# A change to a kernel

A Trainium2 kernel in raw Bass. Each change is traced through the code before it is run; then its result is given, and at the end why.

## The inputs

From the reference program:

~~~python
D_MODEL = 1024
BATCH = 1
SEQ = 256
DEPTH = 1
N_MEM = 256
SSD_EXPAND = 2
D_INNER = SSD_EXPAND * D_MODEL
SSD_HEAD_DIM = 64
SSD_HEADS = D_INNER // SSD_HEAD_DIM
SSD_GROUPS = 4
SSD_STATE = 128
CONV_WIDTH = 4
SSD_CHUNK = 128
XBC_DIM = D_INNER + 2 * SSD_GROUPS * SSD_STATE
MLA_HEADS = 16
QK_NOPE_DIM = 64
QK_ROPE_DIM = 32
QK_HEAD_DIM = QK_NOPE_DIM + QK_ROPE_DIM
V_HEAD_DIM = 64
Q_LORA_RANK = 384
KV_LORA_RANK = 256
ROPE_THETA = 10000.0
Q_BLOCK = 128
XA_HEADS = 4
XA_HEAD_DIM = D_MODEL // XA_HEADS
N_EXPERT_GROUPS = 4
EXPERTS_PER_GROUP = 8
N_EXPERTS = N_EXPERT_GROUPS * EXPERTS_PER_GROUP
TOP_K = 2
D_EXPERT = 256
RMS_EPS = 1e-6
IN_SPLITS = (D_INNER, XBC_DIM, SSD_HEADS, Q_LORA_RANK, KV_LORA_RANK, QK_ROPE_DIM, D_MODEL, D_MODEL)
IN_PROJ_DIM = D_INNER + XBC_DIM + SSD_HEADS + Q_LORA_RANK + KV_LORA_RANK + QK_ROPE_DIM + 2 * D_MODEL
PLE_DIM = 256
MIX_WIDTH = D_MODEL
HG_WIDTH = D_MODEL // 2
HG_HEADS = 4
HG_DK = HG_WIDTH // HG_HEADS
HG_CHUNK = 64
def setup_inputs(seed=0):
    out = dict(first_inputs(seed))
    for name, value in second_inputs(seed + 1).items():
        if name != "x":
            out[name + "_2"] = value
    return out
def setup_inputs(seed=0):
    import zlib
    import numpy as np
    out = dict(_drawn_inputs(seed))
    spreads = {}
    factors = {'ssd_norm': 3.183,
     'q_a_norm': 8.0,
     'kv_a_norm': 4.364,
     'norm_xattn': 5.792,
     'norm_mem': 3.575,
     'b_router_group': 22.523,
     'b_router_expert': 25.839,
     'hg_out_norm_2': 2.814,
     'norm_moe': 6.75,
     'sb_out_norm_2': 2.807}
    for name, (base, spread) in spreads.items():
        noise = np.random.default_rng([zlib.crc32(name.encode()), seed]).standard_normal(out[name].shape)
        drawn = base * np.exp(spread * noise) if base else spread * noise
        out[name] = jnp.asarray(drawn.astype(out[name].dtype))
    for name, factor in factors.items():
        out[name] = (out[name] * factor).astype(out[name].dtype)
    return out
~~~

## The kernel

This version passes the check below. Parts that the changes do not touch are left out, as marked.

~~~python
import numpy as np
import concourse.bass as bass
from concourse import mybir
F32 = mybir.dt.float32
F32R = mybir.dt.float32r
I32 = mybir.dt.int32
U8 = mybir.dt.uint8
ALU = mybir.AluOpType
ACT = mybir.ActivationFunctionType
AX = mybir.AxisListType
KB = 1024
NEG = -1.0e30
EPS = 1e-6
NRAW = 4
PIECE = 2048
# ... lines 16 to 24 left out
    def did(self, name, *label, by=1):
        self.count[name] = self.count.get(name, 0) + by
        if label:
            self.value[label] = name, self.count[name]
        return self.sem(name), by
# ... lines 30 to 39 left out
    def wait_ge(self, sem, n):
        if sem is None:
            assert isinstance(self.e, Idle), n
            return
        key = sem.name
        if self.done.get(key, 0) < n:
            self.done[key] = n
            self.e.wait_ge(sem, n)
# ... lines 48 to 67 left out
    def take(self, *use, among=(0, 1, 2, 3, 4, 5, 6, 7)):
        i = self.turn.get(among, 0)
        self.turn[among] = i + 1
        b = among[i % len(among)]
        n = self.uses.get(b, 0)
        self.uses[b] = n + 1
        self.of[use] = b
        self.marks.value["emptied", *use] = f"{self.name}{b}", n + 1
        return self.tiles[b], (self.marks.sem(f"{self.name}{b}"), n)
    def ps(self, *use):
        return self.tiles[self.of[use]]
    def emptied(self, *use):
        return self.marks.did(f"{self.name}{self.of[use]}")
# ... lines 81 to 169 left out
def build(nc, I, out, parts, vectors):
# ... lines 171 to 181 left out
    hi = [sb(f"whi{i}", [128, PIECE], F32R) for i in range(3)]
    lo = [sb(f"wlo{i}", [128, PIECE], F32R) for i in range(3)]
# ... lines 184 to 188 left out
    T8, T8b = sb("T8", [128, 8, 256], F32), sb("T8b", [128, 8, 256], F32)
    cst_at = at[0]
    cst, ones = sb("cst", [128, 896], F32), sb("ones", [128, 128], F32)
# ... lines 192 to 213 left out
    did, at_, now = marks.did, marks.at, marks.now
    bank, sbank, dbank, tbank, ebank = (Banks(marks, psum, n) for n in ("bank", "sbank", "dbank", "tbank", "ebank"))
# ... lines 216 to 225 left out
    first = {name: p[0] for name, p in place.items()}
    moe0, moe1 = first["e_gate"], first["hz"]
    expert = {(n, e): i for n in ("gate", "up", "down") for e, i in enumerate(place["e_" + n])}
    ffn = {(n, c): i for n in ("gate", "up", "down") for c, i in enumerate(place["f_" + n])}
# ... lines 230 to 326 left out
    sq, sk = R("sq", [128, 4, 256], F32, 16 * KB), R("sk", [128, 4, 256], F32, 20 * KB)
# ... lines 328 to 333 left out
    XP, r1 = R("XP", [128, 8, 256], F32, 0), R("r1", [128, 256], F32, 74 * KB)
# ... lines 335 to 337 left out
    Sps = [six(T8b), R("Sp1", [128, 4, 384], F32, 34 * KB)[:, :, :]]
    MIh, MIl = R("MIh", [128, 8, 256], F32R, 62 * KB), R("MIl", [128, 8, 256], F32R, 0)
    mx = R("mx", [128, 8, 256], F32, 48 * KB)
# ... lines 341 to 343 left out
    fah = [R(f"ffnah{j}", [128, 2, 256], F32R, (44 + 2 * j) * KB) for j in range(2)]
    fal = [R(f"ffnal{j}", [128, 2, 256], F32R, (48 + 2 * j) * KB) for j in range(2)]
    sqb, pp = R("sqb", [128, 8, 256], F32, 40 * KB), R("pp", [128, 8, 256], F32, 0)
    ff, pg = R("ff", [128, 8, 256], F32, 52 * KB), R("pg", [128, 8, 256], F32, 60 * KB)
    id4 = ident.unsqueeze(1).broadcast_to([128, 4, 128])
    nqk4 = n_qk.unsqueeze(1).broadcast_to([128, 4, 128])
    SC = 96.0 ** -0.5
    ru2 = ru[:, :].unsqueeze(1).broadcast_to([128, 2, 256])
    rh2 = rs[:, 256:512].unsqueeze(1).broadcast_to([128, 2, 256])
# ... lines 353 to 358 stand in the diff
            for k in range(kt):
                if ready is not None:
                    w.wait_ge(*ready(k))
                pe.matmul(ps, h(k), xh(k), start=start and k == 0, stop=False, skip_group_check=loose)
                pe.matmul(ps, h(k), xl(k), start=False, stop=False, skip_group_check=loose)
                t = pe.matmul(ps, l(k), xh(k), start=False, stop=stop and k == kt - 1, skip_group_check=loose)
            return t
        def chunk(name, c, xh, xl, kt, ready, nt=2, banks=bank, among=(0, 1, 2, 3, 4, 5, 6, 7), between=None):
            i = first[name] + c
            h, l = split_of(i)
            ps, free = banks.take(name, c, among=among)
            w.wait_ge(*free)
            w.wait_ge(*at_("split", i))
            for j in range(nt):
                if j and between is not None:
                    between()
                t = triple(ps[:, 256 * j:256 * j + 256], lambda k: h[:, k, 128 * j:128 * j + 128], lambda k: l[:, k, 128 * j:128 * j + 128],
                           lambda k: xh[:, k, :], lambda k: xl[:, k, :], kt, ready)
            t.then_inc(*did("w_used", "used", i))
        def chunks_late(name, cs, xh, xl, kt, ready, late):
            pss = {}
            for part in (range(late), range(late, kt)):
                for c in cs:
# ... lines 382 to 387 left out
                    for j in range(2):
                        d, f = pss[c][:, 256 * j:256 * j + 256], slice(128 * j, 128 * j + 128)
                        for k in part:
                            w.wait_ge(*ready(k))
# ... lines 392 to 396 left out
        def chunk_tok(name, c, xh, xl, kt, ready, banks=bank):
            i = first[name] + c
            h, l = split_of(i)
            ps, free = banks.take(name, c)
            w.wait_ge(*free)
            w.wait_ge(*at_("split", i))
            for j in range(2):
                t = triple(ps[:, 256 * j:256 * j + 256], lambda k: xh[:, k, 128 * j:128 * j + 128], lambda k: xl[:, k, 128 * j:128 * j + 128],
                           lambda k: h[:, k, :], lambda k: l[:, k, :], kt, ready)
            t.then_inc(*did("w_used", "used", i))
        def norm_sum(nm, nt, ng=1, banks=bank):
            ps, free = banks.take(nm, "ms")
            v = T8[:, 0:ng * nt, :].rearrange("p (g k) n -> p g k n", g=ng)
            m = nt if nt % 2 else 1
            w.wait_ge(*free)
            w.wait_ge(*at_(nm, "squares"))
# ... lines 413 to 421 stand in the diff
                w.wait_ge(*ready(k))
                for j in range(2):
                    t = pe.matmul(ps[:, 256 * j:256 * j + 256], wt[:, k, 128 * j:128 * j + 128], x[:, k, :],
                                  start=n == j == 0, stop=n == 7, skip_group_check=True)
            t.then_inc(*did("w_used", "used", i))
        def row_sum(nm, ps, acc):
            w.wait_ge(*at_(nm, "acc"))
            for h in range(2):
                t = pe.matmul(ps, ones[:, :], acc[:, h, :], start=h == 0, stop=h == 1)
            return t
        w.wait_ge(*at_("ones"))
        def u_ready(k):
            return at_("n_mix", "lo", k // 2)
        def slim(i, ps):
            wt = plain_of(i)
            w.wait_ge(*at_("loaded", i))
            for k in range(8):
                w.wait_ge(*at_("n_mix", "x", k))
                t = pe.matmul(ps, wt[:, k, :], XP[:, k, :], start=k == 0, stop=k == 7)
            t.then_inc(*did("w_used", "used", i))
        ps, free = bank.take("dt")
        slim(first["dt"], ps[:, 0:256])
        ps, free = bank.take("n_mix", "ms")
        row_sum("n_mix", ps[:, 0:256], T8).then_inc(*did("norm_pe", "n_mix", "ms"))
        for c in range(2):
            chunk_plain(first["lora"] + c, XP, lambda k: at_("n_mix", "x", k), "lora", c, banks=bank)
        ps, free = bank.take("ckv_kpe")
        w.wait_ge(*free)
        for j, name in enumerate(("ckv", "kpe")):
            slim(first[name], ps[:, 256 * j:256 * j + 256])
        ps, free = bank.take("dtk")
# ... lines 453 to 510 left out
        for _ in side:
# ... lines 512 to 522 left out
        for q in range(4):
# ... lines 524 to 528 left out
            w.wait_ge(*at_("n_qa", "lo", 0))
# ... lines 530 to 542 left out
        for q in range(2):
            i = first["kv_b"] + q
            h, l = split_of(i)
            w.wait_ge(*at_("n_ckv", "lo", 0))
# ... lines 547 to 685 left out
        lg_ps, free = bank.take("lg")
# ... lines 687 to 696 left out
        ps, free = bank.take("n_moe", "ms")
        w.wait_ge(*free)
        w.wait_ge(*at_("n_moe", "acc"))
# ... lines 700 to 702 left out
        t.then_inc(*did("norm_pe", "n_moe", "ms"))
# ... lines 704 to 711 left out
        ps, free = bank.take("count")
# ... lines 713 to 717 left out
        ps, free = bank.take("rank")
# ... lines 719 to 740 left out
        def pre2_sum():
# ... lines 742 to 744 left out
            row_sum("n_pre2", ps[:, 256:512], sqb).then_inc(*did("norm_pe", "n_pre2", "ms"))
# ... lines 746 to 748 left out
        ps, free = ebank.take("rcol")
# ... lines 750 to 753 left out
        t.then_inc(*did("norm_pe", "n_pre2", "turned"))
# ... lines 755 to 794 left out
        def stick_z(g):
            w.wait_ge(*at_("emptied", "sk", 1))
            w.wait_ge(*at_("emptied", "sq", 1))
            for hl in range(4):
# ... lines 799 to 803 left out
                pe.matmul(ps[:, 256:384], sk[o:o + 64, tl, 128:256], sq[o:o + 64, tl, 128:256]).then_inc(*did("sb_pe", "sz", hd))
# ... lines 805 to 827 left out
        def half_norm_sum(nm, k0):
            ps, free = ebank.take(nm, "ms")
            w.wait_ge(*free)
            w.wait_ge(*at_(nm, "squares"))
            for k in range(4):
                t = pe.matmul(ps[:, 0:256], ones[:, :], T8[:, k0 + k, :], start=k == 0, stop=k == 3)
            t.then_inc(*did("norm_pe", nm, "ms"))
        chunk("sk", 0, XUh, XUl, 8, None, banks=ebank)
        hgrn_diag()
        hgrn_scores(0)
        chunk("sk", 1, XUh, XUl, 8, None, banks=ebank)
        hgrn_scores(1)
        chunk_tok("hv", 0, XUh, XUl, 8, None, banks=ebank)
        hgrn_scores(2)
        stick_z(0)
        chunk_tok("hv", 1, XUh, XUl, 8, None, banks=ebank)
        hgrn_scores(3)
        stick_z(1)
        chunk_tok("sv", 0, XUh, XUl, 8, None, banks=ebank)
        hgrn_scores(4)
        stick_rem(0)
        chunk_tok("sv", 1, XUh, XUl, 8, None, banks=ebank)
# ... lines 850 to 852 left out
        chunk("hg", 0, XUh, XUl, 8, None, banks=ebank)
        hgrn_scores(7)
        stick_out(0)
        stick_out(1)
        hgrn_out()
        chunk("hg", 1, XUh, XUl, 8, None, banks=ebank, between=lambda: half_norm_sum("n_sb", 4))
        half_norm_sum("n_hg", 0)
        chunk_plain(first["w_out2"], T8b, lambda k: at_("mi", "x", k // 2), "w_out2", 0, ks=(4, 5, 6, 7, 0, 1, 2, 3))
        for c in range(1, 4):
# ... lines 862 to 868 stand in the diff
            h, l = split_of(i)
            ps, free = ebank.take("ffn", n, c, among=(0, 1, 2, 3))
            w.wait_ge(*free)
            w.wait_ge(*at_("split", i))
            for j in range(2):
                t = triple(ps[:, 256 * j:256 * j + 256], lambda k: h[:, k, 128 * j:128 * j + 128], lambda k: l[:, k, 128 * j:128 * j + 128],
                           lambda k: XUh[:, k, :], lambda k: XUl[:, k, :], 8, ready)
            t.then_inc(*did("w_used", "used", i))
        def ffn_down(c):
            i = ffn["down", c]
            h, l = split_of(i)
            for _, free in yb:
                w.wait_ge(*free)
            w.wait_ge(*at_("split", i))
            w.wait_ge(*at_("ffn", "lo", c))
            for d in range(8):
                ps = yb[d // 2][0][:, 256 * (d % 2):256 * (d % 2) + 256]
                t = triple(ps, lambda k: h[:, k, 128 * d:128 * d + 128], lambda k: l[:, k, 128 * d:128 * d + 128],
                           lambda k: fah[c % 2][:, k, :], lambda k: fal[c % 2][:, k, :], 2, start=c == 0 and d % 2 == 0, stop=c == 10, loose=True)
# ... lines 888 to 894 stand in the diff
        row_sum("n_ffn", ps[:, 0:256], T8).then_inc(*did("norm_pe", "n_ffn", "ms"))
        for c in range(11):
            if c < 10:
                ffn_up("gate", c + 1)
                ffn_up("up", c + 1)
            ffn_down(c)
        i = first["ple_proj"]
        h, l = split_of(i)
        w.wait_ge(*at_("split", i))
        w.wait_ge(*at_("pt", "lo"))
        def ple_proj(q):
            ps, free = ebank.take("ple_proj", q, among=(0, 1, 2, 3))
# ... lines 907 to 916 left out
        ps, free = ebank.take("n_post2", "ms", among=(4, 5, 6, 7))
        w.wait_ge(*free)
        row_sum("n_post2", ps[:, 0:256], T8).then_inc(*did("norm_pe", "n_post2", "ms"))
        ple_proj(2)
        ple_proj(3)
        chunk_plain(first["ple_gate"], H, lambda k: at_("post2", k // 2), "ple_gate", 0, among=(4, 5, 6, 7))
        for c in (1, 2):
            chunk("ple_gate", c, XUh, XUl, 8, split_ready("hx"), banks=ebank, among=(4, 5, 6, 7))
# ... lines 925 to 936 left out
    def pe_dense(pe, w):
        for use in routed:
            w.wait_ge(*at_("emptied", *use))
        ps, free = dbank.take("dcombT", among=(0, 1, 2, 3))
# ... lines 941 to 945 left out
        ps, free = dbank.take("rrow", among=(0, 1, 2, 3))
# ... lines 947 to 953 left out
        for _, free in yb:
# ... lines 955 to 987 left out
    def pe_sparse(pe, w):
        for use in routed:
            w.wait_ge(*at_("emptied", *use))
# ... lines 991 to 1082 left out
    def pe_last(pe, w):
        w.wait_ge(*at_("last", "act"))
        w.wait_ge(*at_("last", "shs"))
        ps, free = tbank.take("turn", among=(0,))
        for k in range(2):
            t = pe.transpose(ps[:, 128 * k:128 * k + 128], shs[:, 128 * k:128 * k + 128], ident)
        t.then_inc(*did("last_pe", "last", "turn"))
# ... lines 1090 to 1093 left out
        for f in range(2):
            for k in range(2):
                for e in range(4):
# ... lines 1097 to 1101 left out
                    elif k == 1 and e == 3:
                        t.then_inc(*did("last_pe", "last", "down"))
        w.wait_ge(*at_("last", "pt"))
        for d in range(8):
# ... lines 1106 to 1108 left out
            if d % 2:
                t.then_inc(*did("last_pe", "last", "y", d // 2))
    def act_program(act):
# ... lines 1112 to 1117 left out
        def copy(out, in_, **kw):
            return act.activation(out, in_, ACT.Copy, **kw)
        def ahead(last, stop):
            while state["split"] <= last and state["split"] < stop:
                i = state["split"]
                state["split"] += 1
                if i in unsplit:
                    continue
                w.wait_ge(*at_("loaded", i))
                for t in split_since[i]:
                    if t is not None:
                        w.wait_ge(*at_(*t))
                r, h = raw_of(i), hi[turn_of(i) % 3]
                n = pieces[i][1] * pieces[i][2]
                copy(h[:, 0:n], r).then_inc(*did("w_hi", "hi", i))
        def upcoming(name, c, stop=moe0):
            ahead(first[name] + c + 2, stop)
        def norm(nm, src, nt, D, gain, src_at, free_at, ng=1, hs=None, banks=bank):
# ... lines 1136 to 1140 left out
            act.activation(T8[:, 0:m, :], src[:, 0:m, :], ACT.Square).then_inc(*did("norm_act", nm, "sq" if n % 2 == 0 else "squares"))
# ... lines 1142 to 1147 left out
            ps, r = banks.ps(nm, "ms"), rs[:, 0:256 * ng]
            table(LOGEXP)
            w.wait_ge(*at_(nm, "ms"))
            act.activation(r, ps[:, 0:256 * ng], ACT.Ln, scale=1.0 / D, bias=epsc).then_inc(*banks.emptied(nm, "ms"))
            w.wait_ge(*at_("emptied", nm, "ms"))
            act.activation(r, r, ACT.Exp, scale=-0.5).then_inc(*did("norm_act", nm, "r"))
            yield
            if hs is not None:
                for i, (k0, k1) in enumerate(cuts):
                    w.wait_ge(*at_(nm, "dst", i))
                    copy(hs[:, k0:k1, :], T8b[:, k0:k1, :]).then_inc(*did("norm_act", nm, "hi", i))
# ... lines 1159 to 1161 left out
        def square(nm, dst, src, c):
            act.activation(dst[:, 2 * c:2 * c + 2, :], src, ACT.Square).then_inc(*did("norm_act", nm, "sq", c))
        def root(nm, r, banks, D=1024):
            table(LOGEXP)
            w.wait_ge(*at_(nm, "ms"))
            act.activation(r, banks.ps(nm, "ms")[:, 0:256], ACT.Ln, scale=1.0 / D, bias=epsc).then_inc(*banks.emptied(nm, "ms"))
# ... lines 1168 to 1176 left out
        def evac(dst, *use, func=ACT.Copy, banks=bank):
            w.wait_ge(*at_("used", first[use[0]] + use[1]))
            act.activation(dst, halves(banks.ps(*use)), func).then_inc(*banks.emptied(*use))
# ... lines 1180 to 1288 left out
        for q in range(4):
            upcoming("q_b", q)
            w.wait_ge(*at_("qn", q))
            if q == 0:
                w.wait_ge(*at_("n_ya8", "lo", 1))
            copy(qn[:, 2 * q:2 * q + 2, :], halves(bank.ps("qn", q))).then_inc(*bank.emptied("qn", q))
            w.wait_ge(*at_("used", first["q_b"] + q))
            copy(qp[:, q, :], bank.ps("qp", q)[:, 0:256]).then_inc(*bank.emptied("qp", q))
        for q in range(2):
            upcoming("kv_b", q)
            for r in range(2):
# ... lines 1300 to 1305 left out
                copy(kn[1][64:128, a:a + 2, :], ps[64:128, :, :]).then_inc(*bank.emptied("kn", q, r))
            for j in range(2):
                w.wait_ge(*(at_("v", q, 0) if j == 0 else at_("used", first["kv_b"] + q)))
                copy(V[:, j, 512 * q:512 * q + 512], bank.ps("v", q, j)[:, :]).then_inc(*bank.emptied("v", q, j))
# ... lines 1310 to 1318 left out
        def turned_p(g):
# ... lines 1320 to 1322 left out
            for j in range(2):
                copy(PT0[:, 2 * j:2 * j + 2, :], halves(bank.ps("pT", g, j))).then_inc(*bank.emptied("pT", g, j))
            copy(PT1[:, :, :], halves(bank.ps("pT", g, 2), 4)).then_inc(*bank.emptied("pT", g, 2))
        def values(g):
            w.wait_ge(*at_("o", g))
            copy(OAh[:, 2 * g:2 * g + 2, :], halves(bank.ps("o", g))).then_inc(*did("mla_act", "mla", "oh", g))
# ... lines 1329 to 1352 left out
        for c in range(4):
            upcoming("mla_out", c)
            w.wait_ge(*at_("mix", "sum", c))
            copy(MXh[:, 2 * c:2 * c + 2, :], G[:, 2 * c:2 * c + 2, :]).then_inc(*did("mix_act", "mix", "hi", c))
# ... lines 1357 to 1380 left out
        for c in range(4):
            upcoming("xv", c)
            w.wait_ge(*at_("used", first["xv"] + c))
            copy(v2[:, :, 256 * c:256 * c + 256], halves(bank.ps("xv", c))).then_inc(*bank.emptied("xv", c))
        for mj in range(2):
            for r in range(2):
                w.wait_ge(*at_("xa_pT", mj, r))
                copy(PXT[mj][:, 2 * r:2 * r + 2, :], halves(bank.ps("xpT", mj, r))).then_inc(*bank.emptied("xpT", mj, r))
        for hd in range(4):
            w.wait_ge(*at_("xa_o", hd))
            copy(OXh[:, 2 * hd:2 * hd + 2, :], halves(bank.ps("xo_h", hd))).then_inc(*did("xa_act", "xa", "oh", hd))
        for c in range(4):
            upcoming("xo", c)
            w.wait_ge(*at_("n_xattn", "lo", 1))
# ... lines 1395 to 1401 left out
        w.wait_ge(*at_("n_moe", "ms"))
        sums = bank.ps("n_moe", "ms")[:, 0:8].rearrange("p (j n) -> p j n", j=2)[:, :, 0]
        act.activation(rmoe, sums, ACT.Ln, scale=1.0 / 1024, bias=epsc).then_inc(*bank.emptied("n_moe", "ms"))
        w.wait_ge(*at_("emptied", "n_moe", "ms"))
        act.activation(rmoe, rmoe, ACT.Exp, scale=-0.5).then_inc(*did("norm_act", "n_moe", "r"))
        w.wait_ge(*at_("n_moe", "r"))
        for q in range(2):
            for j in range(2):
                w.wait_ge(*at_("xtok", j, q))
                copy(XT[:, j, 512 * q:512 * q + 512], bank.ps("xtok", j, q)[:, :], scale=rmoe[:, j:j + 1]).then_inc(*bank.emptied("xtok", j, q))
# ... lines 1412 to 1429 left out
        w.wait_ge(*at_("last", "turn"))
        copy(aT[:, :, :], halves(tbank.ps("turn")[:, 0:256])).then_inc(*tbank.emptied("turn"))
        w.wait_ge(*at_("last", "down"))
        copy(Y[:, 0:512], tbank.ps("down", 0)[:, :]).then_inc(*tbank.emptied("down", 0))
        state["table"], state["split"] = LOGEXP, moe1
        end = len(pieces)
# ... lines 1436 to 1444 left out
        for c in range(4):
            for k in (2 * c, 2 * c + 1):
                t = act.activation(sqb[:, k, :], H[:, k, :], ACT.Square, scale=gf[:, k:k + 1])
            t.then_inc(*did("norm_act", "n_pre2", "sq", c))
        ahead(first["hq"] + 1, end)
        w.wait_ge(*at_("n_pre2", "ms"))
        ps = ebank.ps("n_pre2", "ms")
# ... lines 1452 to 1501 left out
        def keys(c):
            evac(sk[:, 2 * c:2 * c + 2, :], "sk", c, banks=ebank)
# ... lines 1504 to 1520 left out
        soft_z(1)
        tokens("sv", sv, 0)
        level(6)
        ahead(first["hg"] + 1, end)
        stick_a(0)
        tokens("sv", sv, 1)
        level(7)
        stick_a(1)
# ... lines 1529 to 1534 stand in the diff
                w.wait_ge(*at_(x, q))
                act.activation(T8[:, k:k + 2, :], halves(ebank.ps(x, q)), ACT.Square).then_inc(*did("norm_act", nm, "squares"))
            for q in range(2):
                for r in range(2):
                    k = k0 + 2 * q + r
# ... lines 1540 to 1560 stand in the diff
            gained("n_ffn", H, col["ffn_pre_norm_2"], c)
            upper_x("n_ffn", c)
        for c in range(4):
            square("n_ffn", T8, H[:, 2 * c:2 * c + 2, :], c)
        ahead(ffn["gate", 0] + 2, end)
        root("n_ffn", ru[:, :], ebank)
        w.wait_ge(*at_("dma", "p"))
        copy(PTh[:, :, :], pT[:, :, :]).then_inc(*did("ffn_act", "pt", "hi"))
        def ffn_act(c):
            s = c % 2
            ahead(ffn["gate", c] + 2, end)
            ahead(ffn["up", c] + 2, end)
            table(SILU)
            w.wait_ge(*at_("emptied", "ffn", "gate", c))
            act.activation(fhs[s][:, :, :], fhs[s][:, :, :], ACT.Silu).then_inc(*did("ffn_act", "ffn", "silu", c))
            w.wait_ge(*at_("emptied", "ffn", "up", c))
            if c > 1:
                w.wait_ge(*at_("used", ffn["down", c - 2]))
            copy(fah[s][:, :, :], fhs[s][:, :, :]).then_inc(*did("ffn_act", "ffn", "hi", c))
        ffn_act(0)
        for c in range(11):
            if c < 10:
                ffn_act(c + 1)
            ahead(ffn["down", c] + 2, end)
        table(LOGEXP)
        ahead(first["ple_proj"], end)
        for c in range(4):
            w.wait_ge(*at_("emptied", "ff", c))
            square("n_post2", T8, ff[:, 2 * c:2 * c + 2, :], c)
        ahead(first["ple_gate"] + 1, end)
        root("n_post2", rs[:, 0:256], ebank)
        for q in range(4):
            w.wait_ge(*(at_("ple_proj", q) if q < 3 else at_("used", first["ple_proj"])))
            copy(pp[:, 2 * q:2 * q + 2, :], halves(ebank.ps("ple_proj", q))).then_inc(*ebank.emptied("ple_proj", q))
        for c in range(4):
            w.wait_ge(*at_("post2", c))
            copy(XUh[:, 2 * c:2 * c + 2, :], H[:, 2 * c:2 * c + 2, :]).then_inc(*did("hx_act", "hx", "hi", c))
# ... lines 1598 to 1604 left out
    def act_dense(act, w, table):
# ... lines 1606 to 1608 left out
        for e in range(32):
            if e > 3:
                w.wait_ge(*at_("used", expert["down", e - 4]))
            w.wait_ge(*at_("used", expert["gate", e]))
            t = act.activation(dhs[e % 4][:, :, :], halves(dbank.ps("dup", "gate", e)), ACT.Silu)
            t.then_inc(*dbank.emptied("dup", "gate", e))
        table(LOGEXP)
        w.wait_ge(*at_("emptied", "dup", "gate", 31))
        act.activation(wsl[0:1, 15:16], ones[0:1, 0:1], ACT.Copy).then_inc(*did("last_act", "last", "act"))
    def act_sparse(act, w, copy, table):
        def gather(g):
            if g:
                w.wait_ge(*at_("used", expert["up", 4 * g - 1]))
            for q in range(2):
                w.wait_ge(*at_("gx", g, q))
                copy(Xg[:, 4 * q:4 * q + 4, :], halves(sbank.ps("gx", g, q), 4)).then_inc(*sbank.emptied("gx", g, q))
# ... lines 1625 to 1631 left out
        copy(combT[:, :], sbank.ps("combT")[:, 0:256]).then_inc(*sbank.emptied("combT"))
        marks.value["moe", "combT_out"] = marks.value["emptied", "combT"]
        table(SILU)
        for g in range(8):
# ... lines 1636 to 1639 left out
            if g == 7:
                t.then_inc(*did("last_act", "last", "act"))
# ... lines 1642 to 1645 left out
            if g == 0:
                w.wait_ge(*at_("moe", "posrow"))
                copy(posrow[:, :, :], halves(sbank.ps("posrow"))).then_inc(*sbank.emptied("posrow"))
# ... lines 1649 to 1652 left out
            copy(aT[:, :, :], halves(sbank.ps("turn", g)[:, 0:256])).then_inc(*sbank.emptied("turn", g))
# ... lines 1654 to 1656 left out
            copy(Y[:, 0:512], sbank.ps("down", g, 0)[:, :]).then_inc(*sbank.emptied("down", g, 0))
    def dve_program(dve):
        w = Once(dve)
        state = {"split": 0}
        def ahead(last, stop):
            while state["split"] <= last and state["split"] < stop:
                i = state["split"]
                state["split"] += 1
                if i in unsplit:
                    continue
                w.wait_ge(*at_("hi", i))
                r, h, l = raw_of(i), hi[turn_of(i) % 3], lo[turn_of(i) % 3]
                n = pieces[i][1] * pieces[i][2]
                dve.tensor_tensor(l[:, 0:n], r, h[:, 0:n].bitcast(F32), ALU.subtract).then_inc(*did("w_lo", "split", i))
        def upcoming(name, c, stop=moe0):
            ahead(first[name] + c + 2, stop)
        def rest(l, src, h):
            return dve.tensor_tensor(l, src, h.bitcast(F32), ALU.subtract)
        def norm(nm, src, nt, D, gain, dst, src_at, free_at, ng=1, hl=None):
# ... lines 1676 to 1680 left out
            if m2 < n:
                dve.tensor_tensor(T8[:, m2:n, :], src[:, m2:n, :], src[:, m2:n, :], ALU.mult).then_inc(*did("norm_dve", nm, "sq2"))
                w.wait_ge(*at_(nm, "sq2"))
            w.wait_ge(*at_(nm, "sq" if n % 2 == 0 else "squares"))
            v = T8[:, 0:n, :].rearrange("p (g k) n -> p g k n", g=ng)
            m = nt
            while m > 1 and m % 2 == 0:
                m //= 2
                t = dve.tensor_tensor(v[:, :, 0:m, :], v[:, :, 0:m, :], v[:, :, m:2 * m, :], ALU.add)
                if m % 2 == 0 and m > 1:
                    t.then_inc(*did("norm_dve"))
                    w.wait_ge(*now("norm_dve"))
                else:
                    t.then_inc(*did("norm_dve", nm, "squares"))
            w.wait_ge(*at_("dma", "const"))
            dve.tensor_tensor(T8b[:, 0:k1, :], src[:, 0:k1, :], gain[:, 0:k1].unsqueeze(2).broadcast_to([128, k1, 256]),
                              ALU.mult).then_inc(*did("norm_dve", nm, "gain1"))
# ... lines 1698 to 1701 left out
            for i, (k0, k1) in enumerate(cuts):
# ... lines 1703 to 1705 left out
                dve.tensor_tensor(dst[:, k0:k1, :], T8b[:, k0:k1, :], rs[:, 256 * g:256 * g + 256].unsqueeze(1).broadcast_to([128, k1 - k0, 256]),
                                  ALU.mult).then_inc(*did("norm_dve", nm, "dst", i))
            if hl is not None:
                for i, (k0, k1) in enumerate(cuts):
                    w.wait_ge(*at_(nm, "hi", i))
                    rest(hl[1][:, k0:k1, :], T8b[:, k0:k1, :], hl[0][:, k0:k1, :]).then_inc(*did("norm_dve", nm, "lo", i))
# ... lines 1712 to 1714 left out
        def lower_x(nm, c):
            f = slice(2 * c, 2 * c + 2)
            w.wait_ge(*at_(nm, "hi", c))
            rest(XUl[:, f, :], XP[:, f, :], XUh[:, f, :]).then_inc(*did("norm_dve", nm, "lo", c))
        def add_square(nm, acc, c):
            if c == 0:
                return
            w.wait_ge(*at_(nm, "sq", c))
            if c > 1:
                w.wait_ge(*at_(nm, "acc", c - 1))
            dve.tensor_tensor(acc[:, 0:2, :], acc[:, 0:2, :], acc[:, 2 * c:2 * c + 2, :], ALU.add).then_inc(*did("norm_dve", nm, "acc", c))
            if c == 3:
                marks.value[nm, "acc"] = marks.value[nm, "acc", 3]
        def add_squares(nm, acc):
            w.wait_ge(*at_(nm, "sq", 0))
            for c in range(1, 4):
                add_square(nm, acc, c)
        def scaled(dst, *use, banks=ebank):
            w.wait_ge(*at_("used", first[use[0]] + use[1]))
            dve.tensor_tensor(dst, halves(banks.ps(*use)), ru2, ALU.mult).then_inc(*banks.emptied(*use))
        def post(nm, x, gain, c, label):
            f = slice(2 * c, 2 * c + 2)
            dve.tensor_tensor(x[:, f, :], x[:, f, :], rs2, ALU.mult).then_inc(*did("norm_dve"))
            w.wait_ge(*now("norm_dve"))
            for k in (2 * c, 2 * c + 1):
                t = dve.scalar_tensor_tensor(out=H[:, k, :], in0=x[:, k, :], scalar=gain[:, k:k + 1], in1=H[:, k, :], op0=ALU.mult, op1=ALU.add)
            t.then_inc(*did("norm_dve", label, c))
        for c in range(4):
            f = slice(2 * c, 2 * c + 2)
            w.wait_ge(*at_("dma", "x", c))
            dve.tensor_tensor(T8[:, f, :], H[:, f, :], H[:, f, :], ALU.mult).then_inc(*did("norm_dve", "n_mix", "sq", c))
            if c:
                w.wait_ge(*at_("n_mix", "sq", 0))
# ... lines 1748 to 1762 left out
        for c in range(4):
            f = slice(2 * c, 2 * c + 2)
            w.wait_ge(*at_("n_mix", "x", 2 * c + 1))
            dve.tensor_tensor(T8b[:, f, :], XP[:, f, :], ru2, ALU.mult).then_inc(*did("norm_dve", "n_mix", "dst", c))
# ... lines 1767 to 1773 left out
        w.wait_ge(*at_("ones"))
# ... lines 1775 to 1777 left out
        for c in range(4):
            f = slice(2 * c, 2 * c + 2)
            w.wait_ge(*at_("n_mix", "hi", c))
            rest(XUl[:, f, :], T8b[:, f, :], XUh[:, f, :]).then_inc(*did("norm_dve", "n_mix", "lo", c))
# ... lines 1782 to 2042 left out
        for c in range(4):
            upcoming("xo", c)
            residual("xo", c)
            if c == 3:
                w.wait_ge(*at_("emptied", "xo", 3))
                dve.tensor_tensor(T8b[:, 6:8, :], H[:, 6:8, :], col["norm_moe"][:, 6:8].unsqueeze(2).broadcast_to([128, 2, 256]),
                                  ALU.mult).then_inc(*did("norm_dve", "n_moe", "x", 3))
            if c:
                w.wait_ge(*at_("n_moe", "sq", 0))
# ... lines 2052 to 2099 left out
        ps = bank.ps("rank")
# ... lines 2101 to 2137 left out
        for j in range(4):
            w.wait_ge(*at_("last", "y", j))
            dve.tensor_tensor(H[:, 2 * j:2 * j + 2, :], H[:, 2 * j:2 * j + 2, :], halves(psum[4 + j]), ALU.add).then_inc(
                *did("joined", "moe", "added", j))
        state["split"] = moe1
        end = len(pieces)
        for i in range(2):
# ... lines 2145 to 2147 left out
            dve.tensor_tensor(T8[:, f, :], H[:, f, :], H[:, f, :], ALU.mult).then_inc(*did("norm_dve", "n_final", "sq"))
# ... lines 2149 to 2151 left out
        w.wait_ge(*at_("n_final", "sq"))
        dve.tensor_tensor(T8[:, 0:4, :], T8[:, 0:4, :], T8[:, 4:8, :], ALU.add).then_inc(*did("norm_dve"))
        w.wait_ge(*now("norm_dve"))
        dve.tensor_tensor(T8[:, 0:2, :], T8[:, 0:2, :], T8[:, 2:4, :], ALU.add).then_inc(*did("norm_dve", "n_final", "acc"))
# ... lines 2156 to 2159 left out
        w.wait_ge(*at_("n_pre2", "ms"))
        w.wait_ge(*at_("n_final", "r_2"))
        dve.scalar_tensor_tensor(out=ru[:, :], in0=ebank.ps("n_pre2", "ms")[:, 256:512], scalar=1.0 / 1024, in1=ru[:, :],
                                 op0=ALU.mult, op1=ALU.mult).then_inc(*ebank.emptied("n_pre2", "ms"))
# ... lines 2164 to 2167 left out
        dve.tensor_tensor(ru[:, :], r1[:, :], rs[:, 0:256], ALU.mult).then_inc(*did("norm_dve", "n_pre2", "r"))
# ... lines 2169 to 2195 left out
        dve.tensor_scalar(rcol8, rows, 0.125, None, ALU.mult).then_inc(*did("norm_dve", "n_pre2", "col8"))
# ... lines 2197 to 2239 left out
        def hgrn_scores(lv):
            if lv == 7:
                w.wait_ge(*at_("hsc", 7))
                dve.tensor_copy(SC0[:, :, 128:256], halves(ebank.ps("hsc", 7), 4)).then_inc(*ebank.emptied("hsc", 7))
                return
            mk = masks[:, 128 * lv:128 * lv + 128].unsqueeze(1).broadcast_to([128, 4, 128])
            for j in range(2):
                w.wait_ge(*at_("hsc", lv, j))
                w.wait_ge(*(at_("emptied", "hsc", lv - 1, j) if lv else at_("emptied", "hdiag", j)))
                dve.copy_predicated(diag[j], mk, halves(ebank.ps("hsc", lv, j), 4)).then_inc(*ebank.emptied("hsc", lv, j))
# ... lines 2250 to 2276 left out
        for j in range(2):
            w.wait_ge(*at_("hdiag", j))
            dve.tensor_tensor(diag[j], halves(ebank.ps("hdiag", j), 4), id4, ALU.mult).then_inc(*ebank.emptied("hdiag", j))
# ... lines 2280 to 2302 left out
        stick_rem(0)
        stick_sp(1)
        weigh(6)
        ahead(first["hg"] + 1, end)
        spread(7)
        hgrn_scores(5)
        stick_rem(1)
        weigh(7)
# ... lines 2311 to 2316 stand in the diff
        for i in (2, 3):
# ... lines 2318 to 2323 stand in the diff
        for i in (0, 1):
            f = slice(2 * i, 2 * i + 2)
            dve.tensor_tensor(T8b[:, f, :], T8b[:, f, :], rh2, ALU.mult).then_inc(*did("mi_dve"))
        w.wait_ge(*now("mi_dve"))
        for i in (0, 1):
# ... lines 2329 to 2349 stand in the diff
        for c in range(4):
            lower_x("n_ffn", c)
        add_squares("n_ffn", T8)
        ahead(ffn["gate", 0] + 2, end)
        w.wait_ge(*at_("pt", "hi"))
        rest(PTl[:, :, :], pT[:, :, :], PTh[:, :, :]).then_inc(*did("ffn_dve", "pt", "lo"))
        def ffn_dve(c):
            s = c % 2
            ahead(ffn["gate", c] + 2, end)
            ahead(ffn["up", c] + 2, end)
            w.wait_ge(*at_("used", ffn["gate", c]))
            w.wait_ge(*at_("n_ffn", "r"))
            if c > 1:
                w.wait_ge(*at_("ffn", "lo", c - 2))
            dve.tensor_tensor(fhs[s][:, :, :], halves(ebank.ps("ffn", "gate", c)), ru2, ALU.mult).then_inc(*ebank.emptied("ffn", "gate", c))
            w.wait_ge(*at_("ffn", "silu", c))
            w.wait_ge(*at_("used", ffn["up", c]))
            dve.tensor_tensor(fhs[s][:, :, :], fhs[s][:, :, :], halves(ebank.ps("ffn", "up", c)), ALU.mult).then_inc(*ebank.emptied("ffn", "up", c))
            w.wait_ge(*at_("ffn", "hi", c))
            w.wait_ge(*at_("emptied", "ffn", "up", c))
            rest(fal[s][:, :, :], fhs[s][:, :, :], fah[s][:, :, :]).then_inc(*did("ffn_dve", "ffn", "lo", c))
        ffn_dve(0)
        for c in range(11):
            if c < 10:
                ffn_dve(c + 1)
            ahead(ffn["down", c] + 2, end)
        ahead(first["ple_proj"], end)
        for c in range(4):
            w.wait_ge(*(at_("ffn_y", c) if c < 3 else at_("used", ffn["down", 10])))
            dve.tensor_tensor(ff[:, 2 * c:2 * c + 2, :], halves(ebank.ps("ff", c)), ru2, ALU.mult).then_inc(*ebank.emptied("ff", c))
            if c:
                w.wait_ge(*at_("n_post2", "sq", 0))
                add_square("n_post2", T8, c - 1)
# ... lines 2383 to 2387 left out
        for c in range(4):
            f = slice(2 * c, 2 * c + 2)
            w.wait_ge(*at_("hx", "hi", c))
            rest(XUl[:, f, :], H[:, f, :], XUh[:, f, :]).then_inc(*did("ffn_dve", "hx", "lo", c))
        ahead(first["ple_gate"] + 2, end)
        def last(f, c):
# ... lines 2394 to 2406 left out
    def dve_dense(dve, w):
# ... lines 2408 to 2412 left out
        for e in range(32):
            x = dhs[e % 4][:, :, :]
            w.wait_ge(*at_("emptied", "dup", "gate", e))
            w.wait_ge(*at_("used", expert["up", e]))
            dve.tensor_tensor(x, x, halves(dbank.ps("dup", "up", e)), ALU.mult).then_inc(*dbank.emptied("dup", "up", e))
# ... lines 2418 to 2422 left out
        dve.memset(shs[:, :], 0.0).then_inc(*did("last_dve", "last", "shs"))
        dve.memset(PT[:, :], 0.0).then_inc(*did("last_dve", "last", "pt"))
    def dve_sparse(dve, w):
# ... lines 2426 to 2435 left out
        for g in range(8):
# ... lines 2437 to 2444 left out
            else:
                t.then_inc(*did("last_dve", "last", "shs"))
# ... lines 2447 to 2454 left out
            if g == 7:
                t.then_inc(*did("last_dve", "last", "pt"))
# ... lines 2457 to 2462 left out
    def pool_program(pool):
        w = Once(pool)
        pool.memset(ones[:, :], 1.0).then_inc(*did("in_pool", "ones"))
# ... lines 2466 to 2480 left out
        w.wait_ge(*at_("n_ckv", "lo", 0))
# ... lines 2482 to 2486 left out
        w.wait_ge(*at_("mix", "lo", 3))
# ... lines 2488 to 2525 left out
    with nc.Block() as block:
        @block.tensor
        def _(e):
            pe_program(e)
        @block.scalar
        def _(e):
            act_program(e)
        @block.vector
        def _(e):
            dve_program(e)
        @block.gpsimd
        def _(e):
            pool_program(e)
        @block.sync
        def _(e):
# ... lines 2541 to 2546 left out
    I = {k: np.asarray(v) for k, v in inputs.items()}
# ... lines 2548 to 2563 left out
~~~

## The check

Each version is built for the chip and then run in the instruction-level simulator with its race detector on. The run must end, and the outputs must be finite and agree with the reference within bounds. A version can fail by a data race, a semaphore race, a deadlock, NaN or inf, wrong values, a read of memory that it has not written, or a refusal by the build. The simulator fills memory that was never written with NaN and refuses most reads of bytes that still belong to an earlier tile.

## Change 1, to the kernel above

~~~diff
--- before.py
+++ after.py
@@ -353,6 +353,9 @@
     rs2 = rs[:, 0:256].unsqueeze(1).broadcast_to([128, 2, 256])
     def halves(ps, a=2):
         return ps[:, :].rearrange("p (a n) -> p a n", a=a)
+    def constant_products(pe, ps, n):
+        for _ in range(n):
+            pe.matmul(ps, ones[:, :], ones[:, :])
     def pe_program(pe):
         w = Once(pe)
         def triple(ps, h, l, xh, xl, kt, ready=None, start=True, stop=True, loose=False):
@@ -413,9 +416,13 @@
             for k in range(m):
                 t = pe.matmul(ps[:, 0:256 * ng], ones[:, :], v[:, :, k, :], start=k == 0, stop=k == m - 1)
             t.then_inc(*did("norm_pe", nm, "ms"))
-        def chunk_plain(i, x, ready, *use, among=(0, 1, 2, 3, 4, 5, 6, 7), ks=(0, 1, 2, 3, 4, 5, 6, 7), banks=ebank):
-            ps, free = banks.take(*use, among=among)
-            w.wait_ge(*free)
+        def chunk_plain(i, x, ready, *use, among=(0, 1, 2, 3, 4, 5, 6, 7), ks=(0, 1, 2, 3, 4, 5, 6, 7), banks=ebank,
+                        bank_=None):
+            if bank_ is None:
+                ps, free = banks.take(*use, among=among)
+                w.wait_ge(*free)
+            else:
+                ps = bank_
             w.wait_ge(*at_("loaded", i))
             wt = plain_of(i)
             for n, k in enumerate(ks):
@@ -862,7 +869,15 @@
             chunk("w_out2", c, MIh, MIl, 8, lambda k: at_("mi", "lo", k // 4), banks=ebank)
         ps, free = ebank.take("n_post1", "ms")
         w.wait_ge(*free)
-        row_sum("n_post1", ps[:, 0:256], T8).then_inc(*did("norm_pe", "n_post1", "ms"))
+        constant_products(pe, ps[:, 256:384], 2)
+        w.wait_ge(*at_("n_post1", "acc", 2))
+        w.wait_ge(*at_("n_post1", "sq", 3))
+        for n, k in enumerate((0, 1, 6, 7)):
+            t = pe.matmul(ps[:, 0:256], ones[:, :], T8[:, k, :], start=n == 0, stop=n == 3)
+        t.then_inc(*did("norm_pe", "n_post1", "ms"))
+        ps, free = ebank.take("ffn", "gate", 0, among=(0, 1, 2, 3))
+        w.wait_ge(*free)
+        constant_products(pe, ps[:, 0:128], 12)
         yb = [ebank.take("ff", j, among=(4 + j,)) for j in range(4)]
         def ffn_up(n, c, ready=None):
             i = ffn[n, c]
@@ -888,7 +903,7 @@
                 if c == 10 and d in (1, 3, 5):
                     t.then_inc(*did("ffn_pe", "ffn_y", d // 2))
             t.then_inc(*did("w_used", "used", i))
-        chunk_plain(ffn["gate", 0], XP, lambda k: at_("n_ffn", "x", k), "ffn", "gate", 0, among=(0, 1, 2, 3))
+        chunk_plain(ffn["gate", 0], XP, lambda k: at_("n_ffn", "x", k), "ffn", "gate", 0, bank_=ps)
         ffn_up("up", 0, split_ready("n_ffn"))
         ps, free = ebank.take("n_ffn", "ms", among=(0, 1, 2, 3))
         w.wait_ge(*free)
@@ -1529,6 +1544,7 @@
         table(SILU)
         w.wait_ge(*at_("emptied", "hg", 0))
         act.activation(hg[:, 0:2, :], hg[:, 0:2, :], ACT.Silu).then_inc(*did("mi_act", "mi", "silu", 0))
+        ahead(first["w_out2"] + 1, end)
         for nm, x, k0 in (("n_sb", "osb", 4), ("n_hg", "oh", 0)):
             for q in range(2):
                 k = k0 + 2 * q
@@ -1540,21 +1556,26 @@
                     t = copy(T8b[:, k, :], ebank.ps(x, q)[:, 256 * r:256 * r + 256], scale=mi_gain[:, k:k + 1])
                 t.then_inc(*ebank.emptied(x, q))
         root("n_sb", rs[:, 0:256], ebank, 512)
+        def upper_mix(i):
+            w.wait_ge(*at_("mi", "x", 2 * i))
+            w.wait_ge(*at_("mi", "x", 2 * i + 1))
+            copy(MIh[:, 4 * i:4 * i + 4, :], T8b[:, 4 * i:4 * i + 4, :]).then_inc(*did("mi_act", "mi", "hi", i))
+        upper_mix(1)
         root("n_hg", rs[:, 256:512], ebank, 512)
         table(SILU)
         w.wait_ge(*at_("emptied", "hg", 1))
         act.activation(hg[:, 2:4, :], hg[:, 2:4, :], ACT.Silu).then_inc(*did("mi_act", "mi", "silu", 1))
-        ahead(first["w_out2"] + 1, end)
-        for i in (1, 0):
-            w.wait_ge(*at_("mi", "x", 2 * i))
-            w.wait_ge(*at_("mi", "x", 2 * i + 1))
-            copy(MIh[:, 4 * i:4 * i + 4, :], T8b[:, 4 * i:4 * i + 4, :]).then_inc(*did("mi_act", "mi", "hi", i))
+        upper_mix(0)
         table(LOGEXP)
         for c in range(4):
             upcoming("w_out2", c, end)
-            evac(mx[:, 2 * c:2 * c + 2, :], "w_out2", c, banks=ebank)
-            w.wait_ge(*at_("emptied", "w_out2", c))
-            square("n_post1", T8, mx[:, 2 * c:2 * c + 2, :], c)
+            if c < 3:
+                evac(mx[:, 2 * c:2 * c + 2, :], "w_out2", c, banks=ebank)
+                w.wait_ge(*at_("emptied", "w_out2", c))
+                square("n_post1", T8, mx[:, 2 * c:2 * c + 2, :], c)
+            else:
+                w.wait_ge(*at_("used", first["w_out2"] + c))
+                square("n_post1", T8, halves(ebank.ps("w_out2", c)), c)
         root("n_post1", rs[:, 0:256], ebank)
         for c in range(4):
             w.wait_ge(*at_("post1", c))
@@ -2311,6 +2332,7 @@
         hgrn_scores(6)
         scaled(hg[:, 0:2, :], "hg", 0)
         hgrn_scores(7)
+        ahead(first["w_out2"] + 1, end)
         w.wait_ge(*at_("emptied", "osb", 0))
         w.wait_ge(*at_("emptied", "osb", 1))
         w.wait_ge(*at_("n_sb", "r"))
@@ -2318,6 +2340,10 @@
             f = slice(2 * i, 2 * i + 2)
             dve.tensor_tensor(T8b[:, f, :], T8b[:, f, :], rs2, ALU.mult).then_inc(*did("mi_dve", "mi", "x", i))
         scaled(hg[:, 2:4, :], "hg", 1)
+        def lower_mix(i):
+            w.wait_ge(*at_("mi", "hi", i))
+            rest(MIl[:, 4 * i:4 * i + 4, :], T8b[:, 4 * i:4 * i + 4, :], MIh[:, 4 * i:4 * i + 4, :]).then_inc(*did("mi_dve", "mi", "lo", i))
+        lower_mix(1)
         w.wait_ge(*at_("emptied", "oh", 0))
         w.wait_ge(*at_("emptied", "oh", 1))
         w.wait_ge(*at_("n_hg", "r"))
@@ -2329,21 +2355,21 @@
             f = slice(2 * i, 2 * i + 2)
             w.wait_ge(*at_("mi", "silu", i))
             dve.tensor_tensor(T8b[:, f, :], T8b[:, f, :], hg[:, f, :], ALU.mult).then_inc(*did("mi_dve", "mi", "x", i))
-        ahead(first["w_out2"] + 1, end)
-        for i in (1, 0):
-            w.wait_ge(*at_("mi", "x", 2 * i))
-            w.wait_ge(*at_("mi", "x", 2 * i + 1))
-            w.wait_ge(*at_("mi", "hi", i))
-            rest(MIl[:, 4 * i:4 * i + 4, :], T8b[:, 4 * i:4 * i + 4, :], MIh[:, 4 * i:4 * i + 4, :]).then_inc(*did("mi_dve", "mi", "lo", i))
+        lower_mix(0)
         for c in range(2):
             upcoming("w_out2", c, end)
         gf = col["norm_final"]
         for k in range(8):
             dve.scalar_tensor_tensor(out=H[:, k, :], in0=H[:, k, :], scalar=gf[:, k:k + 1], in1=r1[:, :],
                                      op0=ALU.mult, op1=ALU.mult).then_inc(*did("norm_dve", "n_final", "h"))
-        for c in range(2, 4):
-            upcoming("w_out2", c, end)
-        add_squares("n_post1", T8)
+        upcoming("w_out2", 2, end)
+        w.wait_ge(*at_("n_post1", "sq", 0))
+        for c in (1, 2):
+            add_square("n_post1", T8, c)
+        upcoming("w_out2", 3, end)
+        w.wait_ge(*at_("used", first["w_out2"] + 3))
+        dve.tensor_copy(mx[:, 6:8, :], halves(ebank.ps("w_out2", 3))).then_inc(*did("norm_dve", "post1", "last"))
+        w.wait_ge(*at_("post1", "last"))
         w.wait_ge(*at_("n_post1", "r"))
         for c in range(4):
             post("n_post1", mx, col["attn_post_norm_2"], c, "post1")
~~~

### Trace

1. Diff in order.
 - `constant_products`: n matmuls of `ones` by `ones` into a given PSUM slice.
 - `chunk_plain`: a `bank_` argument that skips `take` and its wait.
 - PE `n_post1`: 2 constant products into `ps[:, 256:384]`, waits for `acc` 2 and `sq` 3, then four matmuls over T8 rows 0, 1, 6, 7. The take of `("ffn", "gate", 0)` moves forward, followed by 12 constant products.
 - PE `chunk_plain(ffn["gate", 0], ...)` uses `bank_=ps`.
 - ACT: `ahead(first["w_out2"] + 1)` is moved forward; `upper_mix(1)` comes before the `n_hg` root, `upper_mix(0)` after silu 1.
 - ACT `w_out2` loop: c = 3 no longer runs `evac`; it squares straight from PSUM.
 - DVE: `ahead` forward, `lower_mix(1)` early, `lower_mix(0)` late.
 - DVE tail: `add_square` for 1 and 2 only, then a copy of `w_out2` bank 3 to `mx[:, 6:8, :]` with label `("post1", "last")`.

2. Is `constant_products` legal? Its operands are F32 SBUF `ones` [128, 128], its output 128 fp32 columns of a PSUM bank. `w.wait_ge(*at_("ones"))` already stands at the head of the PE program. The bits it sets in columns 256 to 383 are cleared by the later `start=n == 0` matmul into columns 0 to 255. By the Trainium skill's PSUM page, such a first matmul clears the bits of the whole bank over the quadrants it writes. Nothing reads columns 256 to 383 of that use, so the products are harmless.

3. Does gate 0 keep its bank? `ps, free = ebank.take("ffn", "gate", 0, among=(0, 1, 2, 3))` is followed by `w.wait_ge(*free)`. The `ps` inside `ffn_up` and `ffn_down` is local to those functions, so the outer `ps` still names that bank at the call. `start=n == j == 0` resets the bits before the real products. Swapping the order with the `yb` takes does not matter: those use banks 4 to 7 through other `among` keys, and gate 0 uses 0 to 3.

4. Is the four-matmul sum complete? After `add_square` with c = 1 and c = 2, T8[0:2] holds the squares of rows 0 to 5, folded by parity. The PE adds rows 0, 1, 6, 7, which covers all eight. `at_("n_post1", "acc", 2)` is set by `did("norm_dve", nm, "acc", c)` at c = 2, and `sq` 3 by `square`. The `acc` chain waits for `acc` 1 where c > 1, and DVE waits `sq` 0 first. The arithmetic holds.

5. Is `upper_mix(1)` able to run early? It waits for `mi x` 2 and 3, which DVE increments in `for i in (2, 3)` after `n_sb r`. ACT supplies that `r` in `root("n_sb", ...)` just before. DVE needs nothing from ACT in between, so no cycle forms.

6. `lower_mix(1)` lost two explicit waits on `mi x`. It waits for `hi` 1, which ACT increments only after waiting for both x labels. That wait carries the old ones. `lower_mix(0)` is covered in the same way by `hi` 0.
   MIl sits at offset 0. Could PE still be reading earlier data there? DVE has waited for `n_sb r`, whose sum is issued after `hgrn_out()`; the TensorE page says matmuls start and complete in program order. PE readers of the old data are finished; some of the other tenants' lines are left out.

7. Can the earlier `ahead` block ACT? It splits `w_out2` piece 1; piece 0 is consumed plain. The hi ring has 3 slots and piece 0 takes a turn too, so the new piece, which follows hg 0, hg 1 and piece 0, reuses the slot of hg 0. ACT has already waited for `emptied` of `hg` 0, so PE has finished it. The exact `split_since` lines are left out. No dependence on ACT's own later work shows.

8. Last `w_out2` chunk, PE side: `chunk("w_out2", 3, ..., banks=ebank)` calls `banks.take`. Call its bank b with n earlier uses. `take` sets `self.uses[b] = n + 1`, and PE waits for `ebank{b}` to reach n. The next taker of b will therefore be handed n + 1.

9. Who increments `ebank{b}` for that use? Before the change it was `evac(...)`, through `.then_inc(*banks.emptied(*use))`. For c = 0, 1, 2 that still happens.
   For c = 3 ACT runs `square("n_post1", T8, halves(ebank.ps("w_out2", c)), c)`, whose increment is `did("norm_act", nm, "sq", c)`. DVE runs `dve.tensor_copy(mx[:, 6:8, :], ...)` with `.then_inc(*did("norm_dve", "post1", "last"))`. Neither calls `ebank.emptied("w_out2", 3)`.
   `root("n_post1", ...)` empties only `("n_post1", "ms")`, and `post` increments `norm_dve`. So `ebank{b}` remains at n.

10. Is b taken again? Whatever b is, yes. Gate 0, up 0, `n_ffn ms` and gate 1 go round banks 0 to 3. `yb = [ebank.take("ff", j, among=(4 + j,)) for j in range(4)]` takes 4, 5, 6 and 7.
    If b is in 4 to 7, the hang is at `for _, free in yb: w.wait_ge(*free)` in `ffn_down(0)`. If it is in 0 to 3, it comes at that bank's next FFN take, as early as the new gate 0 wait. The possible intermediate user is `n_post1 ms`, but consecutive takes of the default ring use the next bank, not b.

11. Could a later increment raise the count anyway? The next increments of `ebank{b}` come from emptying the next use. That use has not been written, because PE is blocked before it. ACT and DVE need `used`, `ms` or `ffn_y` from PE for those empties. The wait is circular. `Once.wait_ge` skips only values already waited for; n + 1 is new, so it is issued.

12. A second place: ACT's square and DVE's `tensor_copy` both read bank b after `used` of `w_out2` 3, with no order between them. The PSUM page says two engines reading one bank and quadrant at once collide, reads included. They both write elsewhere (T8[6:8] and mx[6:8]), so there is no data conflict beyond the bank. This overlap depends on timing: ACT finishes its earlier items and DVE its `add_square` before each gets there. Whether the detector reports two reads is not settled by the printed lines.

13. Other new accesses: `mx[:, 6:8, :]` is written by DVE, and `w.wait_ge(*at_("post1", "last"))` stands before `post`. That closes it.

14. Ranking: the missing `emptied` for `("w_out2", 3)` leaves PE waiting for n + 1 on every schedule. The unordered pair of reads is earlier in time but only possibly reported. The forecast is a hang at the next taker of that bank, in the FFN part.

Verdict before the run: it deadlocks (chance of passing: 4 in 100).

### Result

The version failed with a data race.

~~~text
PsumBankConflict: PSUM bank conflict (core 0): Activation READ(ps2) and the earlier DVE READ(ps2) both use PSUM bank 2, partitions 0-31, and nothing orders them: the earlier instruction is DVE instruction #701 and engine Activation is only synchronized with DVE instructions through #689.
Prior Instruction I-12629 : DVE TensorCopy wait:S[s_w_used]>=185 out=[dt.float32@mx_200_set+1536:[[2048, 128], [1, 512]]] in=[dt.float32@ps2_set:[[512, 128], [1, 512]]]  update:S[s_norm_dve]++1
Current Instruction I-10888 : ACT Activation wait:S[s_w_used]>=185 out=[dt.float32@T8_64_set+1536:[[2048, 128], [1, 512]]] in=[dt.float32@ps2_set:[[512, 128], [1, 512]], 0, 1, 0] func=ActivationFunctionType.Square  update:S[s_norm_act]++1
~~~

## Trying a fix

Step 12 named the fault: ACT's Square (I-10888) and DVE's TensorCopy (I-12629) both wait only for `s_w_used` 185 and read ps2; ACT is synchronized with DVE through #689, not #701. Step 9's missing `emptied` is needed too, best issued by the later reader, DVE.

~~~diff
--- before.py
+++ after.py
@@ -2369,6 +2369,7 @@
         upcoming("w_out2", 3, end)
         w.wait_ge(*at_("used", first["w_out2"] + 3))
-        dve.tensor_copy(mx[:, 6:8, :], halves(ebank.ps("w_out2", 3))).then_inc(*did("norm_dve", "post1", "last"))
-        w.wait_ge(*at_("post1", "last"))
+        w.wait_ge(*at_("n_post1", "sq", 3))
+        dve.tensor_copy(mx[:, 6:8, :], halves(ebank.ps("w_out2", 3))).then_inc(*ebank.emptied("w_out2", 3))
+        w.wait_ge(*at_("emptied", "w_out2", 3))
         w.wait_ge(*at_("n_post1", "r"))
         for c in range(4):
~~~

DVE now reads the bank after ACT's square, and its copy supplies the one missing increment, covering both reads. `acc` 2 comes before the new wait, so PE's sum needs nothing behind it and no cycle forms. `post` still waits for the copy. The remaining risk is a fault further on that the abort hid, such as a left-out user of an old label or the early gate 0 take; the printed lines show none. Chance of passing: 88 in 100.

The patched version passed the check.

The pass confirms that ordering the copy behind `sq` 3 cures the race, with the square still reading PSUM; the patched version was not run on a chip. Ordering the two reads needs only the `sq` 3 wait; the `emptied` increment mends the separate fault of step 9. The three lines were tested together, so the run does not show that the hang would have come without `emptied`. Given up is the overlap of the two reads. The kept `used` wait is redundant, since ACT waited for it before `sq` 3. The printed lines show no other place to mend.

## Why change 1 failed

The rule is in the Trainium skill's PSUM page: two engines may not access one bank and quadrant at once, reads included. Before the change ACT alone read the bank: `evac` copied it out and the square read `mx`.

The second fault's rule: each use taken from a `Banks` object whose bank is taken again from that same object needs one `emptied` increment, ordered after its last read. Without the increment the bank's next taker waits for good; with one that comes too early, that taker may overwrite data still being read.

A chip would be harmed when the reads overlap: the same page measured ScalarE-read against VectorE-read raising `PSUM_COLLISION` on 20 of 20 executes of overlapping streams, with colliding readers mostly getting wrong data. This kernel on a chip: not run.

The trace in hindsight. Step 12 named the exact pair and step 14 ranked it wrongly. Step 12 says "This overlap depends on timing" and that reporting two reads "is not settled". The cited page includes reads against reads, and the check counts a PSUM bank conflict as a race when nothing orders the accesses, however the timing falls. The two identical `used` waits, with no wait between the engines, were printed.

Step 14 also put the hang first because it holds on every schedule. Yet neither read depends on a later taker of that bank, so both happen on every schedule too, and the conflict is met first.

Steps 8 to 11 describe a second fault; the hang itself was not run. With bank 2, the takes among 0 to 3 give gate 0, up 0 and `n_ffn` `ms` banks 0, 1 and 2 if that ring starts at 0, so the likely stop is the `n_ffn` `ms` wait. The patched version does not have this fault, since its copy increments `ebank.emptied("w_out2", 3)`.

To carry over. When a change makes a second engine read or write a PSUM bank and quadrant that another engine also accesses, look for a wait, direct or through a chain, that orders the two accesses. Look also for one `emptied` increment after the last read if the bank is taken again from the same `Banks` object. A shared wait on the producer does not order two readers, and an unordered pair met earlier in the program outranks a hang at a later use of the bank.
